# A change to a kernel

A Trainium2 kernel in Tile. Each change is traced through the code before it is run; then its result is given, and at the end why.

## The inputs

From the reference program:

~~~python
D_MODEL = 2048
BATCH = 1
SEQ = 256
DEPTH = 1
DEC_BATCH = 8
DEC_SEQ = 4
PAST_LEN = 1024
PAGE_SIZE = 128
D_FF = 5632
RMS_EPS = 1e-6
RW_HEADS = 16
RW_HEAD_DIM = 64
RW_DIM = RW_HEADS * RW_HEAD_DIM
RW_LORA_W = 64
RW_LORA_A = 64
RW_LORA_G = 128
RW_PROJ = 3 * RW_DIM + RW_LORA_W + RW_LORA_A + RW_LORA_G
RW_LN_EPS = 64e-5
NSA_HEADS = 8
NSA_KV_HEADS = 2
NSA_HPG = NSA_HEADS // NSA_KV_HEADS
NSA_HEAD_DIM = 128
NSA_DIM = NSA_HEADS * NSA_HEAD_DIM
NSA_KV_DIM = NSA_KV_HEADS * NSA_HEAD_DIM
CMP_BLOCK = 32
CMP_HID = 256
SEL_BLOCK = 64
TOP_N = 16
WINDOW = 512
N_BUCKETS = 32
REL_MAX_EXACT = 16
REL_MAX_DIST = 1024
Q_BLOCK = 128
NEG_BIG = -1e30
FORCE_BONUS = 1e4
IN_COLS = RW_PROJ + NSA_DIM + 6 * NSA_KV_DIM + 3 * NSA_HEADS + 2 * D_MODEL
kernel_name = "rwkv7_nsa_parallel_macaron_step"
~~~

The reference program's inputs, by name, type and shape:

~~~text
x_prompt: float32 [1, 256, 2048]
x_sample: float32 [8, 4, 2048]
cache_kv: float32 [1, 80, 128, 4, 2, 128]
cache_win: float32 [1, 8, 512, 2, 2, 128]
state_rwkv: float32 [1, 8, 16, 64, 64]
state_shift: float32 [1, 8, 3328]
page_table: int32 [8, 8]
ffn1_pre_g: float32 [1, 2048]
ffn1_post_g: float32 [1, 2048]
ffn1_w1: float32 [1, 2048, 5632]
ffn1_w3: float32 [1, 2048, 5632]
ffn1_w2: float32 [1, 5632, 2048]
mix_pre_g: float32 [1, 2048]
mix_post_g: float32 [1, 2048]
w_in: float32 [1, 2048, 10008]
rw_mu: float32 [1, 3328]
rw_w0: float32 [1, 1024]
rw_w2: float32 [1, 64, 1024]
rw_a0: float32 [1, 1024]
rw_a2: float32 [1, 64, 1024]
rw_g2: float32 [1, 128, 1024]
rw_k_k: float32 [1, 1024]
rw_k_a: float32 [1, 1024]
rw_r_k: float32 [1, 16, 64]
rw_lnx_w: float32 [1, 1024]
rw_lnx_b: float32 [1, 1024]
cmp_pe: float32 [1, 32, 2, 128]
cmp_w1: float32 [1, 2, 4096, 256]
cmp_w2: float32 [1, 2, 256, 128]
w_br_rw: float32 [1, 1024, 2048]
w_br_nsa: float32 [1, 1024, 2048]
w_out: float32 [1, 2048, 2048]
ffn2_pre_g: float32 [1, 2048]
ffn2_post_g: float32 [1, 2048]
ffn2_w1: float32 [1, 2048, 5632]
ffn2_w3: float32 [1, 2048, 5632]
ffn2_w2: float32 [1, 5632, 2048]
rel_bias: float32 [32, 8]
~~~

## The kernel

This version passes the check below. Parts that the changes do not touch are left out, as marked.

~~~python
from contextlib import ExitStack, contextmanager
import numpy as np
import concourse.bass as bass
import concourse.tile as tile
from concourse import mybir
F32 = mybir.dt.float32
F32R = mybir.dt.float32r
I32 = mybir.dt.int32
AF = mybir.ActivationFunctionType
OP = mybir.AluOpType
AX = mybir.AxisListType
PSUM = bass.MemoryType.PSUM
DRAM = bass.MemoryType.DRAM
D = 2048
KT = 16
NP = 256
NS = 32
NT = NP + NS
NB = 8
FF_PARTS = (16, 16, 12)
DECAY_SCALE = 0.5 * float(np.exp(-0.5))
NEG = -1e30
EPS = 1e-6
LN_EPS = 64e-5
QSCALE = 128 ** -0.5
CH = 9
VEC = {}
# ... lines 28 to 32 left out
NVEC = _c
BUCKET_LO = list(range(16)) + [16, 21, 27, 35, 46, 59, 77, 99, 128, 166, 216, 280, 363, 470, 609, 790]
class Ctx:
    pass
def setup(tc, ctx, a):
    nc = tc.nc
    K = Ctx()
    K.tc, K.nc, K.a, K.ctx = tc, nc, a, ctx
    K.queue, K.rate, K.credit = [], 1.0, 0.0
    K.ticks, K.hold = 0, 0
    K.gang = Gang(K)
    K.ahead = lambda: tc.high_priority(offset=4000)
    K.cst = ctx.enter_context(tc.tile_pool(name="cst", bufs=1))
    K.ps = ctx.enter_context(tc.tile_pool(name="ps", bufs=1, space=PSUM))
    K.xnp = ctx.enter_context(tc.tile_pool(name="xnp", bufs=1))
    K.st = ctx.enter_context(tc.tile_pool(name="st", bufs=1))
    K.ring, K.deep = K.st, 4
    K.vec = K.cst.tile([128, NVEC], F32, name="vec")
    nc.sync.dma_start(K.vec, a["vec"])
    K.cg = K.cst.tile([128, CG_W], F32, name="cg")
    K.ident = K.cg[:, 0:128]
    K.mean = K.cg[:, 128:256]
    K.eps = K.cst.tile([128, 2], F32, name="eps")
    nc.vector.memset(K.eps[:, 0:1], EPS)
    nc.vector.memset(K.eps[:, 1:2], LN_EPS)
    K.xhi = K.xnp.tile([128, KT, NT], F32R, name="xhi")
    K.xlo = K.xnp.tile([128, KT, NT], F32R, name="xlo")
    return K
CG_W = 256
@contextmanager
def deeper(K, side, n):
    with K.tc.tile_pool(name="ring", bufs=1, side=side, reuse_waits="tile") as K.ring:
        K.deep = n
        yield
    K.ring, K.deep = K.st, 4
def granule(K, src, w=256, n=4):
    nc = K.nc
    raw = K.st.tile([128, 4, 256], F32, name="raw", bufs=3)[:, :n, :w]
    K.last_dma = nc.sync.dma_start(raw, src)
    for q in range(0, n, 2):
        r = raw[:, q:q + 2]
        hi = K.ring.tile([128, 2, 256], F32R, name="whi", bufs=K.deep)[:, :, :w]
        nc.scalar.copy(hi, r)
        lo = K.ring.tile([128, 2, 256], F32R, name="wlo", bufs=K.deep)[:, :, :w]
        nc.vector.tensor_sub(lo, r, hi.bitcast(F32))
        for k in range(2):
            yield q + k, hi[:, k], lo[:, k]
# ... lines 80 to 93 left out
def force(K):
    r = step(K)
    if r is None:
        K.ticks = K.hold
    return r is not False
def order(K, ins, first):
    K.tc.add_manual_dep(ins, first.name, mybir.DependencyInfo(mybir.DependencyClass.NoSync, mybir.DependencyReason.DATA),
                        reason="order")
class Gang:
    def __init__(self, K):
        self.K, self.on = K, False
        self.block, self.pos = None, 0
        self.ins, self.wrote, self.readers = [], {}, {}
        self.slots, self.dense, self.inside = {}, None, False
    @staticmethod
    def spans(x):
        ap = getattr(x, "bass_ap", None)
        if ap is None:
            return None
        steps = [(int(s), int(n)) for s, n in ap.ap]
        width, rows = int(np.prod(ap.tensor.shape[1:])), steps[0][1]
        base = int(ap.offset)
        part, off = base // width, base % width
        cols = np.array([off])
        for s, n in steps[1:]:
            cols = (cols[:, None] + s * np.arange(n)[None]).ravel()
        return ap.tensor.name, width, slice(part // 32, (part + rows + 31) // 32), cols
    def local(self, x):
        ap = getattr(x, "bass_ap", None)
        return ap is not None and getattr(ap.tensor, "_space", DRAM) != DRAM
    def scan(self):
        block = self.K.nc.cur_bb.bb
        traced = block.instructions
        out = []
        pe = mybir.EngineType.PE
        while self.pos < len(traced):
            i = traced[self.pos]
            self.pos += 1
            at = len(self.ins)
            self.ins.append((i, i.engine == pe))
            if i.engine == pe and not self.inside:
                self.dense = i
            need = set()
            for x in i.ins:
                if not self.local(x):
                    continue
                name, width, parts, cols = self.spans(x)
                if i.engine != pe:
                    self.readers.setdefault(name, set()).add(at)
                if name in self.wrote and i.engine == pe:
                    w = self.wrote[name][parts, cols]
                    need.update(int(v) for v in np.unique(w) if v >= 0)
            for x in i.outs:
                if not self.local(x):
                    continue
                name, width, parts, cols = self.spans(x)
                if name not in self.wrote:
                    self.wrote[name] = np.full((4, width), -1)
                    kind = name.rsplit("_", 1)[0]
                    if kind in ("sc", "tp", "pv"):
                        line = self.slots.setdefault(kind, [])
                        n = 2 if kind == "sc" else 1
                        if len(line) >= n:
                            need.update(self.readers.get(line[-n], ()))
                        line.append(name)
                self.wrote[name][parts, cols] = at
            if i.engine == pe:
                out.append((at, {v for v in need if not self.ins[v][1]}))
        return out
    def close(self, on=False):
        self.inside = True
        found = self.scan()
        self.inside = False
        if not (self.on or on):
            return
        first, have, last = None, set(), None
        for at, need in found:
            if first is None or any(v > first for v in need):
                first, have, last = at, set(need), at
                order(self.K, self.ins[at][0], self.dense)
                continue
            order(self.K, self.ins[at][0], self.ins[last][0])
            last = at
            for v in sorted(need - have):
                self.K.tc.add_manual_dep(self.ins[first][0], self.ins[v][0].name,
                                         mybir.DependencyInfo(mybir.DependencyClass.Sync, mybir.DependencyReason.DATA),
                                         reason="gang")
            have |= need
def follow(K, ins, first):
    K.tc.add_manual_dep(ins.ins, first.ins.name,
                        mybir.DependencyInfo(mybir.DependencyClass.NoSync, mybir.DependencyReason.DATA), reason="order")
def tick(K):
    K.ticks += 1
    K.credit = min(K.credit + K.rate, max(K.rate, 2.0))
    while K.credit >= 1:
        K.credit -= 1
        if not step(K):
            K.credit = 0.0
def drain(K, left=0):
    while len(K.queue) > left and force(K):
        pass
def chain(*gens):
    for g in gens:
        yield from g
# ... lines 198 to 214 left out
def dense_multi(K, specs, xhi, xlo, nm=2, before=None):
    nc = K.nc
    w = 128 * nm
    accs = [[K.ps.tile([128, 512], F32, name="acc", bufs=4)[:, :NT] for _ in range(nm)] for _ in specs]
    n = len(specs[0])
    for gi in range(n):
        if before is not None:
            next(before, None)
        for grans, ac in zip(specs, accs):
            for kk, hi, lo in granule(K, grans[gi], w):
                kt = gi * 4 + kk
                for m in range(nm):
                    ms = slice(m * 128, m * 128 + 128)
                    first = gi == 0 and kk == 0
                    last = gi == n - 1 and kk == 3
                    nc.tensor.matmul(ac[m], hi[:, ms], xhi[:, kt], start=first, stop=False)
                    nc.tensor.matmul(ac[m], hi[:, ms], xlo[:, kt], start=False, stop=False)
                    nc.tensor.matmul(ac[m], lo[:, ms], xhi[:, kt], start=False, stop=last)
            tick(K)
    return accs
def dense(K, grans, xhi, xlo, nm=2):
    return dense_multi(K, [grans], xhi, xlo, nm)[0]
def split_scaled(K, x, hi, lo, g):
    nc = K.nc
    a = nc.scalar.activation(hi, x, AF.Copy, scale=g)
    nc.vector.scalar_tensor_tensor(lo, x, g, hi.bitcast(F32), op0=OP.mult, op1=OP.subtract)
    return a
def split(K, x, hi, lo):
    nc = K.nc
    nc.scalar.copy(hi, x)
    nc.vector.tensor_sub(lo, x, hi.bitcast(F32))
class SumSq:
    def __init__(self, K, pool):
        self.K, self.pool = K, pool
        self.acc, self.last = None, []
    def add(self, x, last=False):
        nc = self.K.nc
        if self.acc is None:
            self.acc = self.pool.tile([128, NT], F32, name="ssacc", bufs=2)
            return nc.scalar.square(self.acc, x)
        sq = self.pool.tile([128, NT], F32, name="sq", bufs=3)
        ins = nc.scalar.square(sq, x)
        if last:
            self.last.append(sq)
        else:
            nc.gpsimd.tensor_tensor(self.acc, self.acc, sq, op=OP.add)
        return ins
    def total(self, t, first, last):
        for q in range(4):
            with self.K.ahead():
                self.K.nc.tensor.matmul(self.sum[32 * q:32 * q + 32], self.K.mean[:, 0:32], t[:, 72 * q:72 * q + 72],
                                        start=first, stop=last, tile_position=(0, 32 * q))
    def rstd(self, out, copy=True):
        K = self.K
        nc = K.nc
        if self.acc is not None:
            self.sum = pst(K, "sc")[:, :72]
            parts = [self.acc] + self.last
            for i, t in enumerate(parts):
                self.total(t, i == 0, i == len(parts) - 1)
        p = self.sum
        s = self.pool.tile([128, 72], F32, name="std", bufs=1)
        with K.ahead():
            nc.scalar.activation(s, p, AF.Sqrt, bias=K.eps[:, 0:1])
        with K.ahead():
            nc.vector.reciprocal(s, s)
        r = pst(K, "pv")[:, :NT]
        for q in range(4):
            nc.tensor.matmul(r[:, 72 * q:72 * q + 72], K.ident[:, 32 * q:32 * q + 1].to_broadcast([128, 128]), s,
                             start=True, stop=True)
        if copy:
            nc.scalar.copy(out, r)
        return r
def sqrt_table(K, ss):
    d = ss.pool.tile([128, 1], F32, name="sqrt0", bufs=1)
    K.nc.scalar.activation(d, ss.acc[:, 0:1], AF.Sqrt)
def enter(K, x, pre, pool, rstd, load=None, upd=None):
    ss = SumSq(K, pool)
    g = K.vec[:, VEC[pre]]
    for gi in range(4):
        if load is not None:
            for kt in (4 * gi, 4 * gi + 2):
                K.nc.sync.dma_start(x[:, kt:kt + 2], load[:, kt:kt + 2])
            if gi == 2:
                K.nc.sync.dma_start(K.cg, K.a["cg"])
        for kt in range(4 * gi, 4 * gi + 4):
            if upd is not None:
                upd(kt)
            last = split_scaled(K, x[:, kt], K.xhi[:, kt], K.xlo[:, kt], g[:, kt:kt + 1])
            if kt < 8:
                done = last
        if load is None and gi >= 2:
            if gi == 2:
                ss.sum = pst(K, "sc")[:, :72]
            parts = range(0, 8) if gi == 2 else range(8, KT)
            for kt in parts:
                K.nc.scalar.square(upd.u[:, kt], x[:, kt])
            K.gang.scan()
            for kt in parts:
                ss.total(upd.u[:, kt], kt == 0, kt == KT - 1)
            K.gang.close(True)
        if gi == 3:
            if load is not None:
                for kt in range(KT):
                    follow(K, ss.add(x[:, kt], kt >= KT - 2), done)
            ss.rstd(rstd)
        yield
def updater(K, x, u, ss, pool):
    nc = K.nc
    r = ss.rstd(None, copy=False)
    last = []
    def upd(kt):
        if kt < 4:
            s = slice(kt, kt + 1)
        elif kt % 2 == 0:
            s = slice(kt, kt + 2)
        else:
            return
        m = nc.vector.tensor_tensor(u[:, s], u[:, s], r[:, None, :].to_broadcast([128, s.stop - s.start, NT]),
                                    op=OP.mult)
        if last:
            follow(K, m, last[-1])
        last.append(nc.vector.tensor_tensor(x[:, s], x[:, s], u[:, s], op=OP.add))
    upd.u = u
    return upd
def leave(K, x, u, ss, pool, y):
    nc = K.nc
    r = ss.rstd(None, copy=False)
    parts = [slice(2 * i, 2 * i + 2) for i in range(KT // 2)]
    last = None
    for i, s in enumerate(parts):
        m = nc.vector.tensor_tensor(u[:, s], u[:, s], r[:, None, :].to_broadcast([128, 2, NT]), op=OP.mult)
        if last is not None:
            follow(K, m, last)
        last = m
    for i, s in enumerate(parts):
        eng = nc.gpsimd if i < 3 else nc.vector
        ins = eng.tensor_tensor(x[:, s], x[:, s], u[:, s], op=OP.add)
        if i >= 3:
            follow(K, ins, last)
            last = ins
        (nc.scalar if i % 2 else nc.sync).dma_start(y[:, s], x[:, s])
def first_pair(K, w1, b1, w3, b3, before):
    return dense_multi(K, [[w1[b1, g] for g in range(4)], [w3[b3, g] for g in range(4)]], K.xhi, K.xlo, before=before)
def ffn(K, first, w1, w3, w2, post, pool, rstd, late=None):
    tc, nc = K.tc, K.nc
    f = pool.tile([128, KT, NT], F32, name="f")
    hhi = pool.tile([128, 16, NT], F32R, name="hhi")
    hlo = pool.tile([128, 16, NT], F32R, name="hlo")
    gh = pool.tile([128, KT], F32, name="gh", bufs=1)
    nc.scalar.mul(gh, K.vec[:, VEC[post]], 0.5)
    ss = SumSq(K, pool)
    def up(a1, blk):
        us = []
        for m in range(2):
            t = pool.tile([128, NT], F32, name="ut", bufs=3)
            nc.vector.tensor_tensor(t, a1[m], rstd, op=OP.mult)
            nc.scalar.activation(t, t, AF.Silu)
            nc.gpsimd.tensor_tensor(t, t, rstd, op=OP.mult)
            us.append(t)
        return us
    t0 = 0
    for part, nt in enumerate(FF_PARTS):
        for b in range(nt // 2):
            blk = t0 // 2 + b
            g1, g3 = ([w[blk, g] for g in range(4)] for w in (w1, w3))
            if blk == 0:
                a1, a3 = first
                us = up(a1, blk)
            else:
                a1 = dense(K, g1, K.xhi, K.xlo)
                us = up(a1, blk)
                a3 = dense(K, g3, K.xhi, K.xlo)
            for m in range(2):
                h = pool.tile([128, NT], F32, name="uh", bufs=2)
                nc.vector.tensor_tensor(h, a3[m], us[m], op=OP.mult)
                split(K, h, hhi[:, 2 * b + m], hlo[:, 2 * b + m])
        for b in range(8):
            if b == 4 and late is not None and part == len(FF_PARTS) - 1:
                late()
            ac = dense(K, [w2[b, t0 // 4 + g] for g in range(nt // 4)], hhi, hlo)
            for m in range(2):
                j = 2 * b + m
                if part == 0:
                    nc.scalar.copy(f[:, j], ac[m])
                else:
                    nc.vector.tensor_tensor(f[:, j], ac[m], f[:, j], op=OP.add)
            if part == len(FF_PARTS) - 1:
                for j in (2 * b, 2 * b + 1):
                    ss.add(f[:, j], b == 7)
                for j in (2 * b, 2 * b + 1):
                    nc.scalar.activation(f[:, j], f[:, j], AF.Copy, scale=gh[:, j:j + 1])
                if b == 6:
                    sqrt_table(K, ss)
        t0 += nt
    return f, ss
CR_W = 616
def cr_const():
# ... lines 413 to 419 left out
    for i, w in ((0, np.ones((32, 32), np.float32)), (1, seq)):
# ... lines 421 to 425 left out
        c[:, 288 + 64 * i:352 + 64 * i] = np.tile(blk, (2, 1))
    for b in range(NB):
        own = (s // 4 == b).astype(np.float32)
        c[:, 416 + b] = np.tile(own, 4)
# ... lines 430 to 434 left out
def shift_evac(K, M, acc, ti, pool):
    nc = K.nc
    P = pool.tile([128, 297], F32, name="P", bufs=4)
    nc.gpsimd.memset(P[:, 0:1], 0.0)
    nc.gpsimd.tensor_copy(P[:, 257:297:5], M.shin[:, ti, :])
    nc.vector.tensor_tensor(P[:, 1:257], acc[:, :NP], M.rstd[:, :NP], op=OP.mult)
    ps = P[:, 257:297].rearrange("p (b t) -> p b t", t=5)[:, :, 1:5]
    nc.vector.tensor_tensor(ps, acc[:, NP:].rearrange("p (b t) -> p b t", t=4),
                            M.rstd[:, NP:].rearrange("p (b t) -> p b t", t=4), op=OP.mult)
    nc.gpsimd.tensor_copy(M.shout[:, ti, :], P[:, 256:297:5])
    return P
def shift_mix(K, M, P, ti, out, pool):
    nc = K.nc
    d = pool.tile([128, 296], F32, name="d", bufs=2)
    nc.gpsimd.tensor_tensor(d, P[:, 0:296], P[:, 1:297], op=OP.subtract)
    mu = K.vec[:, VEC["mu"]][:, ti:ti + 1]
    nc.vector.scalar_tensor_tensor(out[:, :NP], d[:, :NP], mu, P[:, 1:257], op0=OP.mult, op1=OP.add)
    ps = P[:, 257:297].rearrange("p (b t) -> p b t", t=5)[:, :, 1:5]
    ds = d[:, NP:].rearrange("p (b t) -> p b t", t=5)[:, :, 1:5]
    nc.vector.scalar_tensor_tensor(out[:, NP:].rearrange("p (b t) -> p b t", t=4), ds, mu, ps,
                                   op0=OP.mult, op1=OP.add)
def rwkv_prep(K, M, pool):
    nc, a = K.nc, K.a
    vec = lambda n: K.vec[:, VEC[n]]
    cr = pool.tile([128, CR_W], F32, name="cr")
    nc.gpsimd.dma_start(cr, a["cr"])
    M.shin = pool.tile([128, 26, 8], F32, name="shin")
    nc.gpsimd.dma_start(M.shin, a["shin"])
    M.shout = pool.tile([128, 26, 9], F32, name="shout")
    wl = [pool.tile([128, 1024], F32R, name="lw%d" % e) for e in range(2)]
# ... lines 465 to 468 left out
    H = [slice(0, 64), slice(64, 128)]
# ... lines 470 to 473 left out
    lx = [pool.tile([128, NT], F32R, name="lx%d" % e) for e in range(2)]
    ll = [pool.tile([128, NT], F32R, name="ll%d" % e) for e in range(2)]
    for e in range(2):
        nc.vector.memset(ll[e].bitcast(F32), 0.0)
    half = pool.tile([128, 4, 8], F32, name="half")
# ... lines 479 to 482 left out
    l24 = pool.tile([128, NT], F32, name="l24")
    c9 = lambda t: t.rearrange("p (c t) -> p c t", t=32)
    V = Ctx()
    def t288(name, bufs=1):
        return pool.tile([128, NT], F32, name=name, bufs=bufs)
    vts = [pool.tile([128, 10, 64], F32, name="v%d" % i) for i in range(2)]
# ... lines 489 to 505 left out
    def gen_lora(P):
        shift_mix(K, M, P[0], 24, l24, pool)
        nc.scalar.activation(l24[0:64], l24[0:64], AF.Tanh)
        for e in range(2):
            for d in range(2):
                nc.scalar.copy(lx[e][H[d]], l24[H[e]])
            nc.vector.tensor_sub(ll[e][H[e]], l24[H[e]], lx[e][H[e]].bitcast(F32))
        x25 = t288("x25")
        shift_mix(K, M, P[1], 25, x25, pool)
        nc.scalar.activation(x25, x25, AF.Tanh, scale=0.5)
        nc.vector.tensor_scalar(M.sg, x25, 0.5, 0.5, op0=OP.mult, op1=OP.add)
        yield
    def gen_k(j, P):
# ... lines 519 to 561 left out
        inv = pool.tile([128, 72], F32, name="inv")
# ... lines 563 to 566 left out
        for i in range(2):
# ... lines 568 to 587 left out
            kb = pool.tile([128, CH, 64], F32, name="kb", bufs=2)
# ... lines 589 to 594 left out
    def gen_r(j, P):
# ... lines 596 to 605 left out
        for i in range(2):
# ... lines 607 to 612 left out
            p0 = K.ps.tile([128, 8, 64], F32, name="sc", bufs=2)
# ... lines 614 to 631 left out
    def gen_kbt(j):
        for i in range(2):
            hp = 2 * j + i
            transposes(V.kbs[i], M.KBT[:, hp])
            yield
    def gen_v(j, P):
        for i in range(2):
            hp = 2 * j + i
            v = t288("vn", 2)
            shift_mix(K, M, P[i], 16 + hp, v, pool)
            nc.gpsimd.tensor_tensor(M.bv[:, hp], M.bv[:, hp], v, op=OP.mult)
            nc.gpsimd.tensor_scalar(M.bv[:, hp], M.bv[:, hp], vec("lnx_b")[:, hp:hp + 1], None, op0=OP.add)
            nc.scalar.copy(vts[i][:, 0:9, 0:32], c9(v))
        yield
        for i in range(2):
            transposes(vts[i], M.UV[:, 2 * j + i])
            yield
    def proj(blk):
        acc = dense(K, [a["w_in"][blk, g] for g in range(4)], K.xhi, K.xlo)
        drain(K, 1)
        return acc
    def evac(acc, t0):
        return [shift_evac(K, M, acc[i], t0 + i, pool) for i in range(2)]
    acc, first = M.first
    K.rate = 2.0
# ... lines 657 to 662 left out
def rwkv_solve(K, M):
    tc, nc = K.tc, K.nc
    with tc.tile_pool(name="slv", bufs=1, side="right", reuse_waits="tile") as sp:
        nt = sp.tile([128, 32, 32], F32, name="nt")
        nc.gpsimd.dma_start(nt, M.nd.rearrange("e p c s t -> (e p c) s t"))
        xt = sp.tile([128, 32, 32], F32, name="xt")
        pr = sp.tile([128, 32, 32], F32, name="pr")
# ... lines 670 to 687 left out
def rwkv_core(K, M):
    tc, nc, a = K.tc, K.nc, K.a
    HS = [slice(0, 64), slice(64, 128)]
    LO = [slice(0, 32), slice(64, 96)]
    UP = [slice(32, 64), slice(96, 128)]
    def heads():
        for hp in range(8):
            for e in range(2):
                yield hp, e, slice(hp * 64, hp * 64 + 64)
    def av(m1, c, stop):
        for hp, e, cs in heads():
            with K.ahead():
                K.nc.tensor.matmul(m1[HS[e], cs], M.TT(LO[e], hp, c), M.UV[LO[e], hp, c, :], start=hp == 0, stop=stop,
                                 skip_group_check=True)
    def yout(m1, c, pool, m0=None):
# ... lines 703 to 714 left out
        mean = pool.tile([128, 8], F32, name="mean", bufs=2)
# ... lines 716 to 718 left out
        sq = pool.tile([128, 8, 64], F32, name="km", bufs=2)
        nc.scalar.square(sq, yv)
        nc.vector.tensor_reduce(M.var[:, c, :], sq, axis=AX.X, op=OP.add)
    def inv_std(c0, c1):
        v = M.var[:, c0:c1]
        nc.scalar.activation(v, v, AF.Sqrt, bias=K.eps[:, 1:2], scale=1.0 / 64)
        nc.vector.reciprocal(v, v)
    def scaled(c, eng):
        yv = M.UV[:, :, c, :]
        eng.tensor_tensor(yv, yv, M.var[:, c, :, None].to_broadcast([128, 8, 64]), op=OP.mult)
    finish = rwkv_gate(K, M, inv_std, scaled)
    with tc.tile_pool(name="rc", bufs=1, side="right", reuse_waits="tile") as pool:
        S = None
        s0 = [M.TA[:, :, hp, :] for hp in range(8)]
        def load_state(hp):
            follow(K, nc.sync.dma_start(s0[hp], a["state"][hp]), K.last_dma)
        m1 = pst(K, "sc")
        av(m1, 0, True)
        for c in range(8):
            if c:
# ... lines 739 to 742 left out
                SP = pool.tile([128, 8, 64], F32, name="SP", bufs=1)
                nc.gpsimd.tensor_tensor(SP, S, M.PC[:, :, c:c + 1].to_broadcast([128, 8, 64]), op=OP.mult)
            m1s = pool.tile([128, 512], F32, name="m1s", bufs=1)
# ... lines 746 to 761 left out
            Sn = pool.tile([128, 8, 64], F32, name="S", bufs=1)
# ... lines 763 to 767 left out
            S = Sn
# ... lines 769 to 776 left out
        m0 = pool.tile([128, 8, 64], F32, name="SP", bufs=1)
        for hp in range(8):
# ... lines 779 to 786 left out
            km = pool.tile([128, 8, 64], F32, name="km", bufs=2)
# ... lines 788 to 791 left out
        m1s = pool.tile([128, 512], F32, name="m1s", bufs=1)
# ... lines 793 to 806 left out
        W = M.KR.rearrange("p a c t -> p (a c t)")
        g2 = W[:, 0:1024]
        follow(K, nc.sync.dma_start(g2, a["rw_g2"]), K.last_dma)
        U8 = pool.tile([128, 8, 64], F32, name="S", bufs=1)
# ... lines 811 to 813 left out
        def states():
            for hp in range(8):
                sv = s0[hp]
                um = pool.tile([128, 8, 64], F32, name="km", bufs=2)
# ... lines 818 to 859 left out
CN = {}
# ... lines 861 to 865 left out
CN_W = _c
CN_B = CN["exch"].start
CN_A = CN["sel4"].start
OH_W = 1572
def bucket_rows(dist):
    d = np.maximum(np.asarray(dist), 0)
    b = np.searchsorted(np.array(BUCKET_LO), d, side="right") - 1
    return (b[None] == np.arange(32).reshape((32,) + (1,) * d.ndim)).astype(np.float32)
# ... lines 874 to 904 left out
def oh_sample():
    o = np.zeros((4, 32, OH_W), np.float32)
    for t in range(4):
        pos = 1024 + t
        d = np.concatenate([pos - np.arange(1024), pos - 512 - np.arange(512), pos - 31 - 32 * np.arange(32),
                            t - np.arange(4)])
        o[t] = bucket_rows(d)
    return o.reshape(128, OH_W)
def oh_prompt():
    m = np.arange(384)
    o = np.zeros((128, 384 + 512), np.float32)
    o[:32, :384] = bucket_rows(255 - m) * (m <= 255)
    q = np.arange(128)
    d = (np.arange(2) * 128)[:, None, None] + q[None, None, :] - (32 * np.arange(8) + 31)[None, :, None]
    o[:, 384:] = bucket_rows(d).reshape(32, 4, 4, 128).transpose(2, 0, 1, 3).reshape(128, 512)
    return o
def pst(K, name):
    return K.ps.tile([128, 512], F32, name=name, bufs=2 if name == "sc" else 1)
def cn(M, n):
    c = CN[n]
    return M.cnb[:, c] if c.stop <= CN_B else M.cna[:, c.start - CN_B:c.stop - CN_B]
def tables(K, M):
    tc, nc, a = K.tc, K.nc, K.a
    M.plp = tc.tile_pool(name="pl", bufs=1, side="left", reuse_waits="tile")
    pl = M.plp.__enter__()
    M.tlp = tc.tile_pool(name="tl", bufs=1, side="left", reuse_waits="tile")
    tl = M.tlp.__enter__()
    def load(dst, src):
        nc.gpsimd.dma_start(dst, src)
    M.cna = tl.tile([128, CN_A - CN_B], F32, name="cna")
    load(M.cna, a["cn"][:, CN_B:CN_A])
    M.cnb = pl.tile([128, CN_B], F32, name="cnb")
    load(M.cnb, a["cn"][:, 0:CN_B])
    rb = tl.tile([128, 8], F32, name="rb")
    rb2 = M.rb2 = tl.tile([128, 32], F32, name="rb2")
# ... lines 940 to 944 left out
    M.ohp = tl.tile([128, 384 + 512], F32, name="ohp")
    load(M.ohp, a["oh_p"])
    M.oh = tl.tile([128, OH_W], F32, name="oh")
    load(M.oh, a["oh_s"])
    M.pt = pl.tile([1, 64], I32, name="pt")
    load(M.pt, a["page_table"])
    yield 2
    bw = M.bw = tl.tile([128, 128], F32, name="bw")
# ... lines 953 to 961 left out
    tab = tl.tile([8, 384], F32, name="tab")
# ... lines 963 to 966 left out
def nsa_setup(K, M, pool, pa):
    tc, nc, a = K.tc, K.nc, K.a
    M.kct = pool.tile([128, 512], F32, name="kct")
    nc.gpsimd.dma_start(M.kct, M.kcd)
    M.vc = pool.tile([128, 4, 128], F32, name="vc")
    nc.gpsimd.dma_start(M.vc, M.vcd)
    M.hist, M.hist2 = [], []
    M.yn = pool.tile([128, 8, NT], F32, name="yn")
    M.gt = pool.tile([128, 2, 24], F32, name="gt")
    M.vt = pa.tile([128, 2, 4, 128], F32, name="vt")
    M.vn = pool.tile([32, 4, 128], F32, name="vn")
    M.gw = pool.tile([128, 4, 3], F32, name="gw")
    M.bc = pool.tile([128, 2, 8, 8], F32, name="bc")
    M.cs = pool.tile([128, 2, 8, 8], F32, name="cs")
    M.cst = pool.tile([128, 2, 3, 8], F32, name="cst")
    M.cmul = pool.tile([128, 16], F32, name="cmul")
    nc.gpsimd.tensor_copy(M.cmul, cn(M, "cmul"))
    M.SB = pool.tile([128, OH_W], F32, name="SB")
    M.NB = pool.tile([128, 4, 32], F32, name="NB")
    with tc.tile_pool(name="ns", bufs=1, side="right", reuse_waits="tile") as sp:
        gs = sp.tile([32, 24], F32, name="gs")
# ... lines 988 to 1004 left out
        ge = sp.tile([128, 4, 3, 8], F32, name="ge")
# ... lines 1006 to 1023 left out
def compress_new(K, M):
    tc, nc, a = K.tc, K.nc, K.a
    with tc.tile_pool(name="cp", bufs=1, side="left", reuse_waits="tile") as sp:
        pe = sp.tile([128, 2, 32], F32, name="pe")
        nc.gpsimd.dma_start(pe, a["cmp_pe"])
        cw2 = sp.tile([128, 2, 2, 128], F32, name="cw2")
        nc.gpsimd.dma_start(cw2, a["cmp_w2"])
        sel4 = sp.tile([128, 32], F32, name="sel4")
        nc.gpsimd.dma_start(sel4, a["cn"][:, CN["sel4"]])
        px = sp.tile([128, 528], F32, name="px")
        nc.gpsimd.memset(px[:, 512:528], 0.0)
        part = sp.tile([128, 256], F32, name="part")
        for k in range(2):
# ... lines 1037 to 1040 left out
            for gi in range(0, 8, 2):
                raws = []
                for h in range(2):
                    raws.append(sp.tile([128, 4, 256], F32, name="craw", bufs=2))
# ... lines 1045 to 1058 left out
            hid = sp.tile([128, 2, 16], F32, name="hid")
# ... lines 1060 to 1079 left out
def page_loads(K, pt, dst, src, p0, hist, lag=6, pool=False):
# ... lines 1081 to 1092 left out
def compress_cache(K, M, sp):
    tc, nc, a = K.tc, K.nc, K.a
    pt = sp.tile([1, 64], I32, name="pt0")
    follow(K, nc.sync.dma_start(pt, a["page_table"]), K.last_dma)
    ppe = sp.tile([128, 2, 32], F32, name="pe0")
    follow(K, nc.sync.dma_start(ppe, a["cmp_pe"]), K.last_dma)
    cw2 = sp.tile([128, 2, 2, 128], F32, name="cw20")
# ... lines 1100 to 1102 left out
    for k in range(2):
        for s in range(2):
            raw = sp.tile([128, 32, 256], F32, name="craw", bufs=1)
# ... lines 1106 to 1110 left out
            for gi in range(8):
                for q, hi, lo in granule(K, a["cmp_w1"][k, gi]):
                    l = gi * 4 + q
                    pe = ppe[:, k, l:l + 1]
                    xh = sp.tile([128, 256], F32R, name="cxh", bufs=3)
                    xl = sp.tile([128, 256], F32R, name="cxl", bufs=3)
# ... lines 1117 to 1128 left out
            hid = sp.tile([128, 2, 256], F32, name="chid", bufs=1)
            if k == 0:
# ... lines 1131 to 1134 left out
                kc = sp.tile([128, 256], F32, name="kc", bufs=1)
                nc.vector.tensor_copy(kc, pk)
                nc.gpsimd.dma_start(M.kcd[:, 256 * s:256 * s + 256], kc)
            else:
# ... lines 1139 to 1144 left out
                for pk4 in range(2):
# ... lines 1146 to 1150 left out
                    vc = sp.tile([128, 128], F32, name="kc", bufs=1)
# ... lines 1152 to 1154 left out
def attn_prompt(K, M, pool):
    tc, nc, a = K.tc, K.nc, K.a
    bias = pool.tile([128, 8, 256], F32, name="bias")
    with tc.tile_pool(name="pa0", bufs=1, side="right", reuse_waits="tile") as sp:
        rb, oh = M.rb2, M.ohp
        hk = sp.tile([128, 8, 256], F32, name="hk")
# ... lines 1161 to 1180 left out
    def scores(qt, g, br):
# ... lines 1182 to 1184 left out
        s = pool.tile([128, 4, 256], F32, name="ps", bufs=2)[:, :, :nk]
        st = pool.tile([128, 3, 4], F32, name="pst", bufs=2)
# ... lines 1187 to 1205 left out
    for i, (qt, g, br) in enumerate(units):
# ... lines 1207 to 1210 left out
        for kt in range(qt + 1):
# ... lines 1212 to 1215 left out
            pt = pool.tile([128, 512], F32, name="ppt", bufs=2)
# ... lines 1217 to 1227 left out
    ss = []
# ... lines 1229 to 1280 left out
def sample_loads_k(K, M, pk, L):
    a = K.a
    L.k = []
    for i in range(2):
        b = 2 * pk + i
        for hf in range(2):
            kt = M.sl.tile([128, 4, 256], F32, name="ksel", bufs=4)
            for q in range(0, 4, 2):
                page_loads(K, M.pt, kt[:, q:q + 2], a["cache_sel"][:, 0], 8 * b + 4 * hf + q,
                           M.hist)
                yield
            L.k.append(kt)
def sample_loads_w(K, M, pk, L):
    a = K.a
    L.wk = []
    for i in range(2):
        L.wk.append(M.q.rearrange("p a t -> p (a t)")[:, 1024 * i:1024 * i + 1024].rearrange("p (g k) -> p g k", g=2))
        follow(K, K.nc.sync.dma_start(L.wk[i], a["win_k"][2 * pk + i]), K.last_dma)
        yield
def sample_loads_v(K, M, pk, L):
    a = K.a
    L.v = []
    for i in range(2):
        b = 2 * pk + i
        for hf in range(2):
            vt = M.sl.tile([128, 4, 256], F32, name="vsel", bufs=4)
            page_loads(K, M.pt, vt, a["cache_sel"][:, 1], 8 * b + 4 * hf, M.hist2, pool=True)
            L.v.append(vt)
            yield
U32 = [slice(32 * u, 32 * u + 32) for u in range(4)]
def sample_dot(K, L, p, c0, n, rhs):
    for u in range(4):
        with K.ahead():
            K.nc.tensor.matmul(p[U32[u], c0:c0 + n], L.qp[:, u], rhs(u), start=True, stop=True, tile_position=(0, 32 * u))
def sample_max(K, L, s, r):
    nc = K.nc
    nc.vector.tensor_reduce(L.st[:, 0, r:r + 1], s, axis=AX.X, op=OP.max)
    nc.vector.tensor_scalar(L.st[:, 0, r:r + 1], L.st[:, 0, r:r + 1], -1.0, None, op0=OP.mult)
    nc.scalar.activation(s, s, AF.Exp, bias=L.st[:, 0, r:r + 1], accum_out=L.st[:, 1, r:r + 1])
def sample_inv(K, M, L, pk, r):
    nc = K.nc
    nc.vector.tensor_scalar(L.st[:, 1, r:r + 1], L.st[:, 1, r:r + 1], 1e-30, None, op0=OP.max)
    nc.vector.reciprocal(L.st[:, 1, r:r + 1], L.st[:, 1, r:r + 1])
    nc.vector.tensor_tensor(L.st[:, 2, r:r + 1], L.st[:, 1, r:r + 1], M.gw[:, pk, r:r + 1], op=OP.mult)
def sample_query(K, M, pool, pk, L):
    nc = K.nc
    L.qp = pool.tile([128, 4, 32], F32, name="qp", bufs=4)
    nc.gpsimd.memset(L.qp, 0.0)
    for u in range(4):
        b, g = 2 * pk + u // 2, u % 2
        nc.gpsimd.tensor_copy(L.qp[:, u, 0:16].rearrange("p (h t) -> p h t", t=4),
                              M.q[:, 4 * g:4 * g + 4, 256 + 4 * b:260 + 4 * b])
def sample_select(K, M, pool, pk, L):
    nc = K.nc
    L.st = pool.tile([128, 3, 3], F32, name="sst", bufs=3)
    L.e = pool.tile([128, 32], F32, name="ecmp", bufs=3)
# ... lines 1337 to 1343 left out
    im = pool.tile([128, 64], F32, name="im", bufs=2)
# ... lines 1345 to 1350 left out
    mn = pool.tile([128, 2], F32, name="mn", bufs=2)
    L.dr = dr = pool.tile([128, 14], F32, name="dr", bufs=3)
# ... lines 1353 to 1357 left out
def sample_scores(K, M, pool, pk, L):
    nc, wks = K.nc, L.wk
    S = pool.tile([128, 1600], F32, name="S", bufs=2)
# ... lines 1361 to 1379 left out
    pcx = pool.tile([128, 4, 32], F32, name="pcx", bufs=2)
# ... lines 1381 to 1386 left out
def sample_out(K, M, pool, pk, L):
    nc, a = K.nc, K.a
    U = U32
    S, st, pcx, wvs = L.S, L.st, L.pcx, []
    for i in range(2):
        wvs.append(pool.tile([128, 4, 256], F32, name="wv", bufs=2))
        nc.gpsimd.dma_start(wvs[i], a["win_v"][2 * pk + i].rearrange("(p j) f -> p j f", j=4))
    px = pool.tile([128, 384], F32, name="pxt", bufs=2)
# ... lines 1395 to 1404 left out
    def tr(src):
        p = pst(K, "sc")
        for j in range(4):
            with K.ahead():
                K.nc.tensor.transpose(p[:, 128 * j:128 * j + 128], src(j), K.ident)
        pt = pool.tile([128, 4, 128], F32, name="spt", bufs=2)
        nc.scalar.copy(pt, p.rearrange("p (j r) -> p j r", j=4))
        return pt
    def pv(br, pt, rhs):
        for j in range(4):
            for u in range(4):
                with K.ahead():
                    K.nc.tensor.matmul(po[U[u], 128 * br:128 * br + 128], pt[:, j, U[u]], rhs(u, j),
                                     start=False, stop=False, skip_group_check=True, tile_position=(0, 32 * u))
# ... lines 1419 to 1436 left out
    o = pool.tile([128, 128], F32, name="o", bufs=2)
# ... lines 1438 to 1451 left out
def window_out(K, M):
    nc, a = K.nc, K.a
    for b in range(NB):
        follow(K, nc.gpsimd.dma_start(M.o["winK"][b, :, :, 0:508], a["win_k"][b, :, :, 4:512]), K.last_dma)
        yield
        follow(K, nc.gpsimd.dma_start(M.o["winV"][b, 0:508], a["win_v"][b, 4:512]), K.last_dma)
        yield
def side_work(K, M, rp):
    tc, nc = K.tc, K.nc
    pool = lambda name: tc.tile_pool(name=name, bufs=1, side="right", reuse_waits="tile")
    M.biased = False
    core = rwkv_core(K, M)
    def scan():
        K.rate = 2.5
        yield from rwkv_solve(K, M)
        K.rate = 2.5
        for mark in core:
            if mark == "tail":
                break
            yield
    yield from interleave(K, scan(), chain(compress_new(K, M), tables(K, M)))
    K.rate = 3.0
    def prompt():
        yield from core
        yield 2
        rp.__exit__(None, None, None)
        M.np = pool("np")
        np_ = M.np.__enter__()
        M.pa = pool("pa")
        pa = M.pa_ = M.pa.__enter__()
        yield from nsa_setup(K, M, np_, pa)
        yield from attn_prompt(K, M, pa)
    L = [Ctx() for _ in range(4)]
    M.sl = None
    sl = M.slp = tc.tile_pool(name="sl", bufs=1, side="left", reuse_waits="tile")
    def first():
        while not M.biased:
            yield 1
        yield 3
        M.sl = sl.__enter__()
        yield from sample_loads_k(K, M, 0, L[0])
        yield from sample_loads_v(K, M, 0, L[0])
    yield from interleave(K, prompt(), first())
    M.pa.__exit__(None, None, None)
    K.rate = 4.0
# ... lines 1497 to 1512 left out
def gate(K, M, blk):
    nc, a = K.nc, K.a
    acc = dense(K, [a["w_in"][blk, g] for g in range(4)], K.xhi, K.xlo)
    g = M.nq.tile([128, 2, NT], F32, name="gev", tag="g", bufs=3)
    for m in range(2):
        nc.vector.tensor_tensor(g[:, m], acc[m], M.rstd, op=OP.mult)
    nc.scalar.activation(g, g, AF.Tanh, scale=0.5)
    nc.gpsimd.tensor_scalar(g, g, 0.5, 0.5, op0=OP.mult, op1=OP.add)
    return g
class Parts:
    def __init__(self, K, M):
        self.K, self.M, self.t = K, M, {}
        self.hi, self.lo = Part(self, 0), Part(self, 1)
    def get(self, kt):
        if kt not in self.t:
            hi, lo = (self.M.sl.tile([128, NT], F32R, name=n, bufs=4) for n in ("yhi", "ylo"))
            split(self.K, self.M.bv[:, kt], hi, lo)
            self.t[kt] = hi, lo
        return self.t[kt]
class Part:
    def __init__(self, parts, i):
        self.parts, self.i = parts, i
    def __getitem__(self, at):
        return self.parts.get(at[1])[self.i]
def branch(K, w, j, g, hi, lo):
    acc = dense(K, [K.a[w][j, i] for i in range(2)], hi, lo)
    for m in range(2):
        K.nc.vector.tensor_tensor(g[:, m], acc[m], g[:, m], op=OP.mult)
def mixer(K, M):
    tc, nc, a = K.tc, K.nc, K.a
    pool = lambda name, side="right": tc.tile_pool(name=name, bufs=1, side=side, reuse_waits="tile")
    rp_cm = pool("rp")
    rp = rp_cm.__enter__()
    M.cr = rp.tile([128, 8], F32, name="crb")
    nc.gpsimd.dma_start(M.cr, a["cr"][:, 416:424])
    M.KR = rp.tile([128, 8, CH, 64], F32, name="KR")
    TA = rp.tile([128, 8, 8, 64], F32, name="TT")
    TB = rp.tile([128, 8, 64], F32, name="TB")
    M.TA, M.TB = TA, TB
    M.TT = lambda r, hp, c, cols=slice(0, 64): TA[r, hp, c, cols] if c < 8 else TB[r, hp, cols]
    M.KBT = rp.tile([128, 8, CH, 64], F32, name="KBT")
    M.UV = rp.tile([128, 8, CH, 64], F32, name="UV")
    M.PC = rp.tile([128, 8, 16], F32, name="PC")
    M.var = rp.tile([128, CH, 8], F32, name="var")
    def proj(blk):
        return dense(K, [a["w_in"][blk, g] for g in range(4)], K.xhi, K.xlo)
    with pool("ra", "left") as ra:
        rwkv_prep(K, M, ra)
        kv = [proj(17), proj(18)]
        drain(K)
        nc.gpsimd.dma_start(M.o["shift"], M.shout)
    with pool("nq", "left") as M.nq:
        M.q = M.nq.tile([128, 8, NT], F32, name="q")
        M.kv = M.nq.tile([128, 12, NT], F32, name="kv")
        M.ng = M.nq.tile([24, NT], F32, name="ng")
        M.kcp = M.nq.tile([128, 2, 32], F32, name="kcp")
        nc.gpsimd.memset(M.kcp, 0.0)
        M.vcp = M.nq.tile([8, 2, 128], F32, name="vcp")
        K.queue.append(side_work(K, M, rp_cm))
        for j in range(6):
            acc = kv[j] if j < 2 else proj(17 + j)
            for m in range(2):
                nc.vector.tensor_tensor(M.kv[:, 2 * j + m], acc[m], M.rstd, op=OP.mult)
        nc.gpsimd.dma_start(M.o["kvT"], M.kv)
        for j in range(4):
            acc = proj(13 + j)
            for m in range(2):
                nc.vector.scalar_tensor_tensor(M.q[:, 2 * j + m], acc[m], QSCALE, M.rstd, op0=OP.mult, op1=OP.mult)
        acc = dense(K, [a["w_gate"][0, g] for g in range(4)], K.xhi, K.xlo, nm=1)
        nc.vector.tensor_tensor(M.ng, acc[0][0:24], M.rstd[0:24], op=OP.mult)
        nc.scalar.activation(M.ng, M.ng, AF.Tanh, scale=0.5)
        nc.vector.tensor_scalar(M.ng, M.ng, 0.5, 0.5, op0=OP.mult, op1=OP.add)
        for b in range(NB):
            nc.gpsimd.dma_start(M.o["winK"][b, :, :, 508:512], M.kv[:, 8:10, 256 + 4 * b:260 + 4 * b])
        for j in range(8):
            nc.gpsimd.dma_start(M.sg_nsa[j], gate(K, M, 31 + j))
        while M.sl is None:
            force(K)
        for j in range(8):
# ... lines 1592 to 1594 left out
            nc.gpsimd.dma_start(M.mrg[j], g)
        drain(K)
        for g in range(2):
            nc.gpsimd.dma_start(M.o["winV"][:, 508:512, 128 * g:128 * g + 128], M.vn[:, 2 + g])
        M.slp.__exit__(None, None, None)
        M.plp.__exit__(None, None, None)
        hi, lo = K.xhi[:, 0:8], K.xlo[:, 0:8]
        for j in range(8):
            split(K, M.yn[:, j], hi[:, j], lo[:, j])
# ... lines 1604 to 1606 left out
        M.ghi = mg.tile([128, KT, NT], F32R, name="ghi")
        M.glo = mg.tile([128, KT, NT], F32R, name="glo")
        for j in range(8):
            g = M.nq.tile([128, 2, NT], F32, name="gld", tag="g", bufs=3)
            nc.sync.dma_start(g, M.sg_nsa[j])
            r = M.nq.tile([128, 2, NT], F32, name="mld", tag="g", bufs=3)
            nc.sync.dma_start(r, M.mrg[j])
            branch(K, "w_br_nsa", j, g, hi, lo)
            nc.gpsimd.tensor_tensor(g, g, r, op=OP.add)
            split(K, g, M.ghi[:, 2 * j:2 * j + 2], M.glo[:, 2 * j:2 * j + 2])
def body(tc, a, o):
    nc = tc.nc
    with ExitStack() as ctx:
        K = setup(tc, ctx, a)
        M = Ctx()
        M.o = o
        pool = lambda name, side="left": tc.tile_pool(name=name, bufs=1, side=side, reuse_waits="tile")
        dr = ctx.enter_context(tc.tile_pool(name="dr", bufs=1, space=DRAM))
        M.nd = dr.tile([2, 8, 8, 32, 32], F32, name="nd")
        M.xd = dr.tile([128, 32, 32], F32, name="xd")
        M.td = dr.tile([8, 384], F32, name="td")
        M.kcd = dr.tile([128, 512], F32, name="kcd")
        M.vcd = dr.tile([128, 4, 128], F32, name="vcd")
        M.sg_nsa = dr.tile([8, 128, 2, NT], F32, name="sgnsa")
        M.mrg = dr.tile([8, 128, 2, NT], F32, name="mrg")
        xs = dr.tile([128, KT, NT], F32, name="xs")
        M.rstd = K.cst.tile([128, NT], F32, name="rstdm")
        with pool("x1") as xp, pool("fp") as fp:
            cc = pool("cc", "right")
            x = xp.tile([128, KT, NT], F32, name="x")
            rstd = fp.tile([128, NT], F32, name="rstd")
            first = first_pair(K, a["f1_w1"], 0, a["f1_w3"], 0, enter(K, x, "f1_pre", fp, rstd, load=a["xT"]))
            K.queue.append(compress_cache(K, M, cc.__enter__()))
            K.rate = 0.7
            ring = deeper(K, "right", 10)
            def swap():
                drain(K)
                cc.__exit__(None, None, None)
                ring.__enter__()
            f, ss = ffn(K, first, a["f1_w1"], a["f1_w3"], a["f1_w2"], "f1_post", fp, rstd, swap)
            M.first = first_pair(K, a["w_in"], 12, a["w_in"], 4,
                                 enter(K, x, "mix_pre", fp, M.rstd, upd=updater(K, x, f, ss, fp)))
            ring.__exit__(None, None, None)
            for q in range(4):
                nc.sync.dma_start(xs[:, 4 * q:4 * q + 4], x[:, 4 * q:4 * q + 4])
        with pool("mid") as M.mid:
            M.bv = M.mid.tile([128, 8, NT], F32, name="bv")
            M.sg = M.mid.tile([128, NT], F32, name="sg")
            K.gang.on = True
            mixer(K, M)
            K.gang.on = False
        with pool("x2") as xp:
            x = xp.tile([128, KT, NT], F32, name="x")
            rstd = xp.tile([128, NT], F32, name="rstd2")
            for q in range(4):
                nc.sync.dma_start(x[:, 4 * q:4 * q + 4], xs[:, 4 * q:4 * q + 4])
            with pool("fo") as fo, deeper(K, "left", 10):
                f = fo.tile([128, KT, NT], F32, name="f")
                ss = SumSq(K, fo)
                for b in range(8):
                    ac = dense(K, [a["w_out"][b, g] for g in range(4)], M.ghi, M.glo)
                    for m in range(2):
                        ss.add(ac[m], b == 7)
                    for m in range(2):
                        j = 2 * b + m
                        nc.scalar.activation(f[:, j], ac[m], AF.Copy, scale=K.vec[:, VEC["mix_post"]][:, j:j + 1])
                    if b == 6:
                        sqrt_table(K, ss)
                M.mg.__exit__(None, None, None)
                first = first_pair(K, a["f2_w1"], 0, a["f2_w3"], 0,
                                   enter(K, x, "f2_pre", fo, rstd, upd=updater(K, x, f, ss, fo)))
            with pool("fp2") as fp:
                K.queue.append(window_out(K, M))
                K.rate = 0.1
                f, ss = ffn(K, first, a["f2_w1"], a["f2_w3"], a["f2_w2"], "f2_post", fp, rstd)
                leave(K, x, f, ss, fp, o["y"])
def blocks(w, nb=256):
    k, n = w.shape
    return np.ascontiguousarray(w.reshape(k // 512, 4, 128, n // nb, nb).transpose(3, 0, 2, 1, 4))
def feat(v):
    return np.asarray(v).reshape(-1, 128).T
def cg_const():
    c = np.zeros((128, CG_W), np.float32)
    c[:, 0:128] = np.eye(128)
    c[:, 128:256] = 1.0 / D
    return c
def lay_out(i):
# ... lines 1694 to 1701 left out
    return {
        "xT": c(x.reshape(NT, KT, 128).transpose(2, 1, 0)),
        "vec": c(np.concatenate([feat(i[n][0]) for n in vecs], 1)),
        "cg": cg_const(),
        "cr": cr_const(),
        "cn": cn_const(),
        "oh_s": oh_sample(),
        "oh_p": oh_prompt(),
        "f1_w1": blocks(i["ffn1_w1"][0]),
        "f1_w3": blocks(i["ffn1_w3"][0]),
        "f1_w2": blocks(i["ffn1_w2"][0]),
        "f2_w1": blocks(i["ffn2_w1"][0]),
        "f2_w3": blocks(i["ffn2_w3"][0]),
# ... lines 1715 to 1736 left out
OUTS = {
    "y": (128, KT, NT),
    "kvT": (128, 12, NT),
    "winK": (8, 128, 2, 512),
# ... lines 1741 to 1745 left out
def kernel(**inputs):
# ... lines 1747 to 1750 left out
    for name, v in lay_out(inputs).items():
        arrays[f"in_{name}_dram"] = v
        a[name] = nc.dram_tensor(f"in_{name}_dram", v.shape, mybir.dt.from_np(v.dtype), kind="ExternalInput").ap()
    for name, shape in OUTS.items():
        o[name] = nc.dram_tensor(f"out_{name}_dram", shape, F32, kind="ExternalOutput").ap()
# ... lines 1756 to 1764 left out
    ss = r["rwkv_s"].reshape(8, 2, 64, 8, 64).transpose(3, 0, 1, 4, 2).reshape(8, 16, 64, 64)
# ... lines 1766 to 1771 left out
~~~

## The check

Each version is built for the chip and then run in the instruction-level simulator with its race detector on. The run must end, and the outputs must be finite and agree with the reference within bounds. A version can fail by a data race, a semaphore race, a deadlock, NaN or inf, wrong values, a read of memory that it has not written, or a refusal by the build. The simulator fills memory that was never written with NaN and refuses most reads of bytes that still belong to an earlier tile. Tile gives a tile its slot at its first write; tiles of one tag take their slots in the order in which the code first writes them, while other ready work may be reordered; a deadlock over slots is found when the kernel is built.

## Change 1, to the kernel above

~~~diff
--- before.py
+++ after.py
@@ -289,36 +289,46 @@
     d = ss.pool.tile([128, 1], F32, name="sqrt0", bufs=1)
     K.nc.scalar.activation(d, ss.acc[:, 0:1], AF.Sqrt)
 def enter(K, x, pre, pool, rstd, load=None, upd=None):
+    nc = K.nc
     ss = SumSq(K, pool)
     g = K.vec[:, VEC[pre]]
     for gi in range(4):
         if load is not None:
             for kt in (4 * gi, 4 * gi + 2):
-                K.nc.sync.dma_start(x[:, kt:kt + 2], load[:, kt:kt + 2])
+                (nc.scalar if gi < 2 else nc.sync).dma_start(x[:, kt:kt + 2], load[:, kt:kt + 2])
             if gi == 2:
-                K.nc.sync.dma_start(K.cg, K.a["cg"])
+                nc.sync.dma_start(K.cg, K.a["cg"])
         for kt in range(4 * gi, 4 * gi + 4):
             if upd is not None:
                 upd(kt)
-            last = split_scaled(K, x[:, kt], K.xhi[:, kt], K.xlo[:, kt], g[:, kt:kt + 1])
-            if kt < 8:
-                done = last
+            split_scaled(K, x[:, kt], K.xhi[:, kt], K.xlo[:, kt], g[:, kt:kt + 1])
         if load is None and gi >= 2:
             if gi == 2:
                 ss.sum = pst(K, "sc")[:, :72]
             parts = range(0, 8) if gi == 2 else range(8, KT)
             for kt in parts:
-                K.nc.scalar.square(upd.u[:, kt], x[:, kt])
+                nc.scalar.square(upd.u[:, kt], x[:, kt])
             K.gang.scan()
             for kt in parts:
                 ss.total(upd.u[:, kt], kt == 0, kt == KT - 1)
             K.gang.close(True)
-        if gi == 3:
-            if load is not None:
-                for kt in range(KT):
-                    follow(K, ss.add(x[:, kt], kt >= KT - 2), done)
+        if load is None and gi == 3:
             ss.rstd(rstd)
         yield
+def first_norm(K, x, u, pool, rstd):
+    ss = SumSq(K, pool)
+    yield 4
+    for k0 in (0, 8):
+        for kt in range(k0, k0 + 8, 2):
+            K.nc.scalar.square(u[:, kt:kt + 2], x[:, kt:kt + 2])
+        yield 1
+    ss.sum = pst(K, "sc")[:, :72]
+    K.gang.scan()
+    for kt in range(KT):
+        ss.total(u[:, kt], kt == 0, kt == KT - 1)
+    K.gang.close(True)
+    ss.rstd(rstd)
+    yield
 def updater(K, x, u, ss, pool):
     nc = K.nc
     r = ss.rstd(None, copy=False)
@@ -356,9 +366,10 @@
         (nc.scalar if i % 2 else nc.sync).dma_start(y[:, s], x[:, s])
 def first_pair(K, w1, b1, w3, b3, before):
     return dense_multi(K, [[w1[b1, g] for g in range(4)], [w3[b3, g] for g in range(4)]], K.xhi, K.xlo, before=before)
-def ffn(K, first, w1, w3, w2, post, pool, rstd, late=None):
+def ffn(K, first, w1, w3, w2, post, pool, rstd, late=None, f=None):
     tc, nc = K.tc, K.nc
-    f = pool.tile([128, KT, NT], F32, name="f")
+    if f is None:
+        f = pool.tile([128, KT, NT], F32, name="f")
     hhi = pool.tile([128, 16, NT], F32R, name="hhi")
     hlo = pool.tile([128, 16, NT], F32R, name="hlo")
     gh = pool.tile([128, KT], F32, name="gh", bufs=1)
@@ -1635,7 +1646,11 @@
             cc = pool("cc", "right")
             x = xp.tile([128, KT, NT], F32, name="x")
             rstd = fp.tile([128, NT], F32, name="rstd")
+            f = fp.tile([128, KT, NT], F32, name="f")
+            K.rate = 1.0
+            K.queue.append(first_norm(K, x, f, fp, rstd))
             first = first_pair(K, a["f1_w1"], 0, a["f1_w3"], 0, enter(K, x, "f1_pre", fp, rstd, load=a["xT"]))
+            drain(K)
             K.queue.append(compress_cache(K, M, cc.__enter__()))
             K.rate = 0.7
             ring = deeper(K, "right", 10)
@@ -1643,7 +1658,7 @@
                 drain(K)
                 cc.__exit__(None, None, None)
                 ring.__enter__()
-            f, ss = ffn(K, first, a["f1_w1"], a["f1_w3"], a["f1_w2"], "f1_post", fp, rstd, swap)
+            f, ss = ffn(K, first, a["f1_w1"], a["f1_w3"], a["f1_w2"], "f1_post", fp, rstd, swap, f)
             M.first = first_pair(K, a["w_in"], 12, a["w_in"], 4,
                                  enter(K, x, "mix_pre", fp, M.rstd, upd=updater(K, x, f, ss, fp)))
             ring.__exit__(None, None, None)
~~~

### Trace

1. Diff inventory.
 - `enter`: the x loads of `gi` 0 and 1 move from `nc.sync` to `nc.scalar`. `done`, `follow` and the `ss.add` loop are removed for the load case. `ss.rstd(rstd)` now runs only when `load is None`.
 - `first_norm` (new generator): squares x into `u` (16 x 288 fp32), with PSUM tags "sc" and "pv", `K.mean`, `K.ident`, and tag "std" in pool `fp`.
 - `ffn`: takes an optional `f`.
 - `body`: `f` is created earlier in `fp`. `K.rate` becomes 1.0, `first_norm` is queued, and `drain(K)` follows `first_pair`. `f` is passed on to `ffn`.

2. Moved DMAs. `(nc.scalar if gi < 2 else nc.sync).dma_start(x[:, kt:kt + 2], ...)` is an fp32 to fp32 copy. The Trainium skill's DMA page states that plain copies issued from ACT use the hardware generator, as those from SP do, so the operand is legal. ACT and SP DMAs have no completion order between them. Each `split_scaled` reads only its own `x[:, kt]`, and Tile places the wait on that column pair's DMA. Nothing depended on all x loads sharing one queue. This closes.

3. Removed `follow(K, ss.add(...), done)`. These were NoSync order edges that kept the squares behind the splits of `kt < 8`. They carried no data. Their consumer `ssacc` is also gone from this `SumSq`, so no wait is missing for another reader.

4. `rstd` with `self.acc is None`. The branch is skipped and `p = self.sum`. `first_norm` sets `ss.sum = pst(K, "sc")[:, :72]` before its totals. "sc" has two slots and "pv" has one, and each is one bank of 512 fp32. The totals write partitions 32q to 32q+31, columns 0 to 71, with `start` at kt 0 and `stop` at kt 15. Each quadrant is its own zero region, so the four groups in one bank are independent under the skill's PSUM page. All 16 trips add up in order. The divisor 1/2048 is in `K.mean`. The values would be right if `u` is right.

5. `K.mean` and `K.ident` come from `nc.sync.dma_start(K.cg, K.a["cg"])`, traced at `gi == 2`. The totals must be traced after that. `first_norm` reaches them on its fourth resumption, so the tick count must be worked out.

6. Gang. `K.gang.scan()` outside `inside` sets `self.dense` to the last traced matmul. `close(True)` then finds 64 total matmuls. The first one is ordered after `dense`, and the later ones after the previous one. The needed squares and the `cg` DMA have indices below `first`, so sync edges are added to `first`. Does this form a cycle? The squares depend on x DMAs alone, and those do not depend on the totals. No cycle arises from these lines.

7. `f` and `rstd`. `f` is written by the squares, read by the totals, then overwritten by `nc.scalar.copy(f[:, j], ac[m])` in part 0. Tile tracks that write after read. `drain(K)` finishes the generator before `ffn`, so `rstd` is written before `up` reads it. `f` is 18432 bytes per partition, the same tile as before in the same pool, coexisting with `cc` as before. Tags `sq` and `ssacc` see fewer uses. No space growth is visible.

8. Tick schedule. `dense_multi` has two specs and four `gi`. `next(before, None)` runs at the top of each `gi`, and `tick(K)` runs once per spec. The resulting trace order is:
 - enter gi 0 (x 0..3), ticks 1, 2
 - enter gi 1 (x 4..7), ticks 3, 4
 - enter gi 2 (x 8..11, cg), ticks 5, 6
 - enter gi 3 (x 12..15), ticks 7, 8.

 With `K.rate = 1.0`, `K.credit` reaches 1 on every tick, giving one `step` per tick. A held step sets credit to 0 and the next tick restores it to 1.

9. When do the yields resume? `step` is left out. `force` shows its held case: `if r is None: K.ticks = K.hold`, after which the next call must proceed. So a step is held only while `K.ticks` is below `K.hold`. How `K.hold` is derived from the yielded number is not printed. The direct reading is the tick count plus that number.

10. Hand run on that reading:
 - Tick 1: `first_norm` starts and gives `yield 4`, so hold is 5. Ticks 2, 3 and 4 are held.
 - Tick 5: the squares for k0 = 0 read x 0..7, traced at gi 0 and 1. These are written. `yield 1` makes hold 6.
 - Tick 6: the squares for k0 = 8 read `x[:, 8:10]`, `x[:, 10:12]`, `x[:, 12:14]` and `x[:, 14:16]`. Columns 8..11 were loaded by enter gi 2. Columns 12..15 are loaded only by enter gi 3, between ticks 6 and 7.
 - Tick 7: the totals and `rstd` run. `cg` was traced at gi 2, which settles step 5.

11. Who writes x 12..15 before the squares of tick 6? `x = xp.tile(...)` is fresh, `x1` is the first use of that pool, and its only earlier writes are columns 0..11. The read has no earlier writer in trace order, so Tile draws no read-after-write edge. It draws the reverse: the gi 3 DMA waits for the square. The square therefore reads bytes never written on any schedule.

12. Test of the other reading. If `yield n` skips n whole ticks, the halves run at ticks 6 and 8. Tick 8 follows enter gi 3, and all of x is loaded. The totals then come in `drain(K)` with everything in place. The printed lines do not exclude this. `while not M.biased: yield 1` fits "not before the next tick", which is the reading of step 10.

13. Engine neighbours. The squares on ACT sit between hi copies of granules, and the operand `[128, 2, 288]` in SBUF is legal for ACTIVATE. `s` in the broadcast matmuls is fp32 as before.

14. Weighing. Everything except the tick count closes: queues, PSUM, gang edges, and the life of `f` and `rstd`. On the direct reading of the hold, the second half of the squares is traced one tick before x 12..15 is loaded, and the failure is certain on every schedule. Its first sign would be a read of never-written memory. Since the hold rule is unprinted, a pass remains quite possible. In that case the riskiest access is `x[:, 14:16]` in `first_norm`, closed by the gi 3 DMA being traced before tick 8. The forecast is the unwritten read, held with moderate confidence.

Verdict before the run: it reads memory that it has not written, or goes out of bounds (chance of passing: 46 in 100).

### Result

The version read memory that it had not written, or went out of bounds.

~~~text
RuntimeError: Attempt to read data for sbuf tensor x_92 (id: 12) accessed memory that's uninitialized
~~~

## Trying a fix

Steps 10 and 11 found it: the uninitialized tensor x_92 of the message is the tile x, whose columns 12 to 15 are squared at tick 6, before enter gi 3 loads them. Each half must wait for the trace of its loads, whatever the hold rule.

~~~diff
--- before.py
+++ after.py
@@ -299,4 +299,5 @@
             if gi == 2:
                 nc.sync.dma_start(K.cg, K.a["cg"])
+            K.loaded = gi
         for kt in range(4 * gi, 4 * gi + 4):
             if upd is not None:
@@ -320,4 +321,6 @@
     yield 4
     for k0 in (0, 8):
+        while K.loaded < k0 // 4 + 1:
+            yield 1
         for kt in range(k0, k0 + 8, 2):
             K.nc.scalar.square(u[:, kt:kt + 2], x[:, kt:kt + 2])
~~~

The second half now yields until K.loaded is 3, so its squares come at tick 7 and the totals at tick 8 or in drain(K). All of x and cg are written by then. The loop cannot hang in drain(K), because first_pair has run all four groups of enter. No space is added. The remaining risk is a fault in the gang edges or bank timing that the first one hid. Chance of passing: 85 in 100.

The patched version passed the check.

The run confirms that the patched version passes; it was not run on a chip. The patch cures the fault under any hold rule, since `K.loaded` follows the traced loads. It gives up tracing the squares of 8..11 before `gi` 3. The message names the tile and not the columns, so columns 12 to 15 and tick 6 in the cause, like ticks 7 and 8 in the forecast, rest on the left-out `step`. On the reading of step 10 the guard finds the loads of the first half traced already, so no run proves it needed there.

## Why change 1 failed

The rule is Tile's: a read depends on the writers traced before it, and a load traced later waits for the read instead. A queued generator's place in the trace is set by ticks, which know nothing of the loads.

Before the change, `ss.add` stood in `enter` itself under `if gi == 3:`, after all the loads.

A chip would be harmed too (not run): the square would take whatever bytes SBUF held, and the wrong sum would go into `rstd`.

The trace in hindsight. The forecast was right and by the real cause. Steps 10 and 11 decided it. The result speaks against the reading of step 12: skipping n whole ticks would have put the halves at ticks 6 and 8 and read nothing unwritten. Steps 10 and 12 both rested on `step`, which is left out.

One detail is false. Step 6 says of the squares and the `cg` DMA that "sync edges are added to `first`". What the first matmul itself needs goes into `have` through `first, have, last = at, set(need), at`, so `cg` and the first square get no manual edge and rely on Tile's own. Only the needs of later matmuls that `have` lacks are added. The verdict does not depend on this.

To carry over. When a queued generator reads a tile that another generator loads piece by piece, check by numbering the ticks and resumptions, or make certain by a guard such as `K.loaded`, that every load of the pieces it reads is traced before the read, because Tile orders by trace order.
